# A change to a kernel

A Trainium2 kernel in Tile. Each change is traced through the code before it is run; then its result is given, and at the end why.

## The inputs

From the reference program:

~~~python
D_MODEL = 1024
BATCH = 1
SEQ = 2048
DEPTH = 1
DEC_BATCH = 1
DEC_SEQ = 32
PAST_LEN = 256
CHUNK = 64
BAND_CHUNKS = 8
A_WINDOW = BAND_CHUNKS * CHUNK
N_HEADS_A = 8
HEAD_DIM_A = 64
WIDTH_A = N_HEADS_A * HEAD_DIM_A
REL_CLIP = 256
N_HEADS_B = 4
KEY_DIM_B = 64
VAL_DIM_B = 128
WIDTH_BK = N_HEADS_B * KEY_DIM_B
WIDTH_BV = N_HEADS_B * VAL_DIM_B
GATE_RANK = 16
GATE_TAU = 16.0
GLA_BLOCK = 16
N_MEM = 256
N_HEADS_MEM = 4
HEAD_DIM_MEM = D_MODEL // N_HEADS_MEM
D_FF = -(-(8 * D_MODEL) // (3 * 256)) * 256
MIX_WIDTH = WIDTH_A + WIDTH_BV
IN_SIZES = (WIDTH_A, WIDTH_A, WIDTH_A, WIDTH_BK, WIDTH_BK, WIDTH_BV, GATE_RANK, WIDTH_BV)
IN_OFFSETS = tuple(int(v) for v in np.cumsum(IN_SIZES)[:-1])
IN_WIDTH = sum(IN_SIZES)
EPS = 1e-6
kernel_name = "hybrid_chunkband_gla_stream_step"
_drawn_inputs = setup_inputs
def setup_inputs(seed: int = 0) -> dict:
    key = jax.random.key(seed)
    ks = iter(jax.random.split(key, 40))
    nrm = lambda shape, scale: jax.random.normal(next(ks), shape, jnp.float32) * scale
    gain = lambda shape: 1.0 + nrm(shape, 0.05)
    a_keep = min(A_WINDOW, PAST_LEN)
    L = DEPTH
    return {
        "x_prompt": nrm((BATCH, SEQ, D_MODEL), 1.0),
        "x_sample": nrm((DEC_BATCH, DEC_SEQ, D_MODEL), 1.0),
        "mem_prompt": nrm((BATCH, N_MEM, D_MODEL), 1.0),
        "cache_a_k": nrm((L, DEC_BATCH, a_keep, N_HEADS_A, HEAD_DIM_A), 1.0),
        "cache_a_v": nrm((L, DEC_BATCH, a_keep, N_HEADS_A, HEAD_DIM_A), 1.0),
        "state_gla": nrm((L, DEC_BATCH, N_HEADS_B, KEY_DIM_B, VAL_DIM_B), 1.0),
        "cache_mem_k": nrm((L, DEC_BATCH, N_MEM, N_HEADS_MEM, HEAD_DIM_MEM), 1.0),
        "cache_mem_v": nrm((L, DEC_BATCH, N_MEM, N_HEADS_MEM, HEAD_DIM_MEM), 1.0),
        "g_pre_mix": gain((L, D_MODEL)),
        "w_in": nrm((L, D_MODEL, IN_WIDTH), D_MODEL ** -0.5),
        "rel_bias": nrm((L, N_HEADS_A, 2 * REL_CLIP + 1), 0.2),
        "w_alpha2": nrm((L, GATE_RANK, WIDTH_BK), GATE_RANK ** -0.5),
        "b_alpha": nrm((L, WIDTH_BK), 0.1),
        "g_gla_out": gain((L, WIDTH_BV)),
        "w_o": nrm((L, MIX_WIDTH, D_MODEL), MIX_WIDTH ** -0.5),
        "g_post_mix": gain((L, D_MODEL)),
        "g_pre_mem": gain((L, D_MODEL)),
        "g_mem": gain((L, D_MODEL)),
        "w_mq": nrm((L, D_MODEL, D_MODEL), D_MODEL ** -0.5),
        "w_mk": nrm((L, D_MODEL, D_MODEL), D_MODEL ** -0.5),
        "w_mv": nrm((L, D_MODEL, D_MODEL), D_MODEL ** -0.5),
        "w_mo": nrm((L, D_MODEL, D_MODEL), D_MODEL ** -0.5),
        "g_post_mem": gain((L, D_MODEL)),
        "g_pre_ffn": gain((L, D_MODEL)),
        "w_ffn_gate": nrm((L, D_MODEL, D_FF), D_MODEL ** -0.5),
        "w_ffn_up": nrm((L, D_MODEL, D_FF), D_MODEL ** -0.5),
        "w_ffn_down": nrm((L, D_FF, D_MODEL), D_FF ** -0.5),
        "g_post_ffn": gain((L, D_MODEL)),
    }
def setup_inputs(seed=0):
    import zlib
    import numpy as np
    out = dict(_drawn_inputs(seed))
    spreads = {}
    factors = {}
    for name, (base, spread) in spreads.items():
        noise = np.random.default_rng([zlib.crc32(name.encode()), seed]).standard_normal(out[name].shape)
        drawn = base * np.exp(spread * noise) if base else spread * noise
        out[name] = __import__('jax').numpy.asarray(drawn.astype(out[name].dtype))
    for name, factor in factors.items():
        out[name] = (out[name] * factor).astype(out[name].dtype)
    return out
~~~

## The kernel

This version passes the check below. Parts that the changes do not touch are left out, as marked.

~~~python
from contextlib import ExitStack
from functools import partial
import concourse.bass as bass
import concourse.tile as tile
from concourse import mybir
from concourse._compat import with_exitstack
F32 = mybir.dt.float32
F32R = mybir.dt.float32r
AF = mybir.ActivationFunctionType
ALU = mybir.AluOpType
AX = mybir.AxisListType
PSUM = bass.MemoryType.PSUM
DRAM = bass.MemoryType.DRAM
P = 128
D = 1024
KT = D // P
# ... lines 17 to 26 left out
def even_split(total, cap):
    n = -(-total // cap)
    base = (total // n) // 2 * 2
    out = [base] * n
    left = total - base * n
    i = 0
    while left > 0:
        out[i] += 2
        left -= 2
# ... lines 36 to 39 left out
        self.tc, self.eng, self.on, self.last = tc, eng, False, None
# ... lines 41 to 53 left out
def encoder_step(ctx, tc, ins, outs):
    nc = tc.nc
    ACT, DVE, POOL, SP = nc.scalar, nc.vector, nc.gpsimd, nc.sync
# ... lines 57 to 59 left out
    dpool = ctx.enter_context(tc.tile_pool(name="dpool", bufs=1, space=DRAM))
    RW = dict(reuse_waits="tile")
# ... lines 62 to 71 left out
    def load_gain(gname):
        gt = cpool.tile([P, KT], F32, name=gname)
# ... lines 74 to 77 left out
    def split(hi, lo, src, lo_eng=None):
        ACT.copy(hi, src)
        if lo_eng is None:
            flip[0] += 1
            lo_eng = lo_set[0][flip[0] % len(lo_set[0])]
        lo_eng.tensor_tensor(out=lo, in0=src, in1=hi.bitcast(F32), op=ALU.subtract)
    def rstd_of(pool, ps_ap, n, count, name, bufs=2):
# ... lines 85 to 88 left out
    def norm_fm(pool, pspool, xs, n, name, tag="dense", rbufs=2):
        acc = pool.tile([P, n], F32, tag="nacc", name=name + "_acc")
        for k in range(KT):
# ... lines 92 to 97 left out
        ps = pspool.tile([P, 512], F32, tag=tag, name=name + "_ps")
        PE.matmul(ps[:, :n], lhsT=ones, rhs=acc, start=True, stop=True)
        return rstd_of(pool, ps[:, :n], n, D, name + "_r", rbufs)
    def apply_split(pool, xs, g, r, n, dst, name):
        for k in range(KT):
# ... lines 103 to 105 left out
            split(hi, lo, hf, POOL)
    def w_piece(wp, src, name, lo_eng=None):
        kk, m = src.shape[1], src.shape[2]
        with tc.high_priority(offset=PRI):
            raw = wp.tile([P, 544], F32, tag="wraw", name=name + "_r")[:, : kk * m].rearrange("p (k m) -> p k m", k=kk)
            SP.dma_start(raw, src)
            w = wp.tile([P, 2, 544], F32R, tag="wsp", name=name + "_s")
            hi = w[:, 0, : kk * m].rearrange("p (k m) -> p k m", k=kk)
            lo = w[:, 1, : kk * m].rearrange("p (k m) -> p k m", k=kk)
            split(hi, lo, raw, lo_eng)
        return hi, lo
    def load_w(wp, src, c0, width, name, lo_eng=None):
        kk = 544 // max(width, 128)
        res = []
        for k0 in range(0, KT, kk):
# ... lines 121 to 124 left out
    def mm3(ps, parts, first=True, last=True, skip=False):
# ... lines 126 to 130 left out
    def weave(*lists, lead=1.0):
        todo = [((i + 0.5) / len(items) * (1.0 if li else lead), li, i, it) for li, items in enumerate(lists) for i, it in enumerate(items)]
        return [it for *_, it in sorted(todo, key=lambda x: x[:3])]
    PB = [(0, 256), (512, 384), (1280, 400)]
    PBLK = [(s, 2 * h) for s, h in PB]
    BLK = [(0, 512), (512, 512), (1024, 512), (1536, 544)]
    NB = len(BLK)
# ... lines 138 to 148 left out
    h1d = [dpool.tile([D, n], F32, name=f"h1d{b}") for b, (_, n) in enumerate(BLK)]
    mkd = dpool.tile([D, NMEM], F32, name="mkd")
    mvd = dpool.tile([NMEM, D], F32, name="mvd")
    CB = [(i * 416, 416) for i in range(5)]
# ... lines 153 to 164 left out
    HK = KT // 2
# ... lines 166 to 201 left out
    with ExitStack() as ph:
        def pool(name, bufs, **kw):
            return ph.enter_context(tc.tile_pool(name=name, bufs=bufs, **RW, **kw))
# ... lines 205 to 211 left out
        py = pool("ppy", 3, space=PSUM)
# ... lines 213 to 230 left out
                        rst["ps", c] = pt.tile([P, 512], F32, tag="pt", name=f"xn{b}_{c}")
# ... lines 232 to 264 left out
        def operands(b, raw):
            h = PB[b][1]
            ops, tail = [], None
            if b == len(PB) - 1:
                tail = kp.tile([P, 2, KT, 32], F32R, name="tail")
                for (kh, c), r in raw.items():
                    t = tail[:, :, kh * HK : kh * HK + HK, c * 16 : c * 16 + 16]
                    split(t[:, 0], t[:, 1], r[:, :, h - 16 : h], DVE)
            def put(v, eng):
                m_ = mps[len(ops)].tile([P, 2, HK, 400], F32R, tag="mov", name=f"mi{b}_{len(ops)}")
                split(m_[:, 0, :, :h], m_[:, 1, :, :h], v, eng)
                ops.append((m_[:, 0, :, :h], m_[:, 1, :, :h]))
# ... lines 277 to 279 left out
            return wp.tile([P, WCH], F32, tag="wraw", name=name, bufs=4)
        def wsplit(v, name):
            kk, m = v.shape[1], v.shape[2]
            w = wp.tile([P, 2, WCH // 2], F32R, tag="wsp", name=name)[:, :, : kk * m].rearrange("p e (k m) -> p e k m", k=kk)
            split(w[:, 0], w[:, 1], v)
# ... lines 285 to 295 left out
        def weights_tm(col, low, name, tail):
            W = 264 if low else 256
            ops, extra = [], []
            with tc.high_priority(offset=PRI):
                raws = []
                for kq in range(2):
                    raw = []
                    for kh in range(2):
                        r = wtile(f"{name}_r{kh}{kq}")[:, : 4 * W].rearrange("p (k a m) -> p k a m", k=2, a=2)
# ... lines 305 to 325 left out
            Y = py.tile([P, 512], F32, tag="py", name=name + "_Y")[:, :h]
            Z = py.tile([P, 512], F32, tag="py", name=name + "_Z")[:, :h]
# ... lines 328 to 342 left out
        def tm_unit(b, ops, tail, col, low, dst, name):
            s, h = PB[b]
            W = 264 if low else 256
            nt = h // P
            w, extra = weights_tm(col, low, name, tail is not None)
            st = [stage(f"{name}_st{c}")[:, : nt * 2 * W].rearrange("p (t a m) -> p t a m", t=nt, a=2) for c in range(2)]
            cp = [cpp.tile([P, 800], F32, tag="cp", name=f"{name}_c{i}")[:, : nt * W].rearrange("p (t m) -> p t m", t=nt) for i in range(3)]
            bank = lambda p_, tag, nm: [p_.tile([P, 512], F32, tag=tag, name=f"{name}_{nm}{t}")[:, :W] for t in range(nt)]
            def prod(ps, i, t, first):
                mm3(ps, [((ops[i][0][:, k, t * P : t * P + P], ops[i][1][:, k, t * P : t * P + P]), tuple(x[:, k % 2] for x in w[i][k // 2])) for k in range(HK)], first, True, not first)
            def tail_prod(ps, ww, kh):
                mm3(ps[:32, :W], [((tail[:, 0, kh * HK + k], tail[:, 1, kh * HK + k]), tuple(x[:, k % 2] for x in ww[k // 2])) for k in range(HK)], kh == 0, True, kh == 1)
# ... lines 355 to 401 left out
            if tail is not None:
                sl = cpp.tile([P, 800], F32, tag="cp", name=name + "_tail")[:32, : 2 * W].rearrange("p (a m) -> p a m", a=2)
                for a in range(2):
                    ACT.copy(sl[:, a], T[a][:32, :W])
# ... lines 406 to 426 left out
        def keys(b, ops, u):
# ... lines 428 to 431 left out
            for a in range(2):
                c = 2 * u + a
                split(hi[:, a], lo[:, a], st[:, a])
# ... lines 435 to 467 left out
        def bias_head(h):
            fl = fls.pop(h)
            nb = fl[:, 640:1280]
            for j in range(2):
                ps = pt.tile([P, 512], F32, tag="pt", name=f"flp{h}_{j}")
                PE.matmul(ps[:, :320], lhsT=anti, rhs=fl[:, j * 320 : j * 320 + 320], start=True, stop=True)
                ACT.mul(nb[:, j * 320 : j * 320 + 320], ps[:, :320], -1.0)
            DVE.memset(nb[0:64, 576:640], BIG)
            DVE.memset(nb[64:128, 0:64], BIG)
            SP.dma_start(nbd[h], nb)
        items, raw = quarters(0, True)
        with tc.high_priority(offset=2 * PRI):
            for it in items:
                it()
        for b in range(len(PB)):
            ops, tail = operands(b, raw)
            units = [partial(tm_unit, b, ops, tail, 1024, True, vad[b], f"wva{b}")]
            units += [partial(queries, b, ops, u) for u in range(2)] + [partial(keys, b, ops, u) for u in range(2)]
            units += [partial(gla_qk, b, ops, 1536, qbd, 0.125, f"wqb{b}"), partial(gla_qk, b, ops, 1792, kbd, None, f"wkb{b}")]
            units += [partial(gates, b, ops, u) for u in range(2)]
            units += [partial(tm_unit, b, ops, tail, 2048, False, vbd[b], f"wvb{b}")]
            extra = []
            if b == 0:
                extra += [partial(load_gain, g) for g in ("g_post_mix", "g_pre_mem", "g_mem", "g_post_mem", "g_pre_ffn", "g_post_ffn")]
            if b == 1:
                extra += [bias_rows] + [f for h in range(HA) for f in (partial(bias_load, h), partial(bias_head, h))]
            if b + 1 < len(PB):
                items, raw = quarters(b + 1)
                extra += items
            for it in units[:1] + weave(units[1:-1], extra) + units[-1:]:
                it()
        SP.dma_start(outs["av_t"], vad[-1][256:])
    lo_set[0] = [POOL, DVE, POOL]
    wph = ctx.enter_context(ExitStack())
    wp = wph.enter_context(tc.tile_pool(name="wpool", bufs=4, **RW))
    with ExitStack() as ph:
        def pool(name, bufs, **kw):
            return ph.enter_context(tc.tile_pool(name=name, bufs=bufs, **RW, **kw))
        lp = pool("al", 2)
        kp = pool("ac", 1)
        up = pool("au", 4)
# ... lines 509 to 515 stand in the diff
        pm = pool("apm", 2, space=PSUM)
        pd = pool("apd", 1, space=PSUM)
        def xtile(name):
            return xp.tile([P, 1088], F32, tag="xw", name=name)
        rs = {}
        def stats(src, n, name):
            acc = kp.tile([P, 544], F32, tag="rs", name=name + "_r")[:, :n]
            rs[name] = acc
            def part(k):
                raw = sp.tile([P, 544], F32, tag="hr", name=f"{name}_x{k}")[:, :n]
                SP.dma_start(raw, src[k * P : (k + 1) * P, :])
                if k == 0:
                    ACT.activation(acc, raw, AF.Square)
                else:
                    sq = sp.tile([P, 544], F32, tag="st", name=f"{name}_sq{k}")[:, :n]
                    ACT.activation(sq, raw, AF.Square)
                    (POOL if k % 2 else DVE).tensor_tensor(out=acc, in0=acc, in1=sq, op=ALU.add)
                if k == KT - 1:
                    c0 = 0
                    for ci, cn in enumerate(even_split(n, 512)):
                        ps = pm.tile([P, 512], F32, tag="gla", name=f"{name}_n{ci}")
                        PE.matmul(ps[:, :cn], lhsT=ones, rhs=acc[:, c0 : c0 + cn], start=True, stop=True)
                        ACT.activation(acc[:, c0 : c0 + cn], ps[:, :cn], AF.Ln, bias=eps_t, scale=1.0 / D)
                        c0 += cn
                    ACT.activation(acc, acc, AF.Exp, scale=-0.5)
            return [partial(part, k) for k in range(KT)]
        def scaled(raw, src, k, g, r):
            SP.dma_start(raw, src[k * P : (k + 1) * P, :])
            if g is not None:
                DVE.scalar_tensor_tensor(out=raw, in0=raw, scalar=gains[g][:, k : k + 1], in1=r, op0=ALU.mult, op1=ALU.mult)
        def load_mov(src, n, name, order=range(KT), g=None, r=None):
            mv = {}
            for k in order:
                raw = sp.tile([P, 544], F32, tag="hr", name=f"{name}_r{k}")[:, :n]
                scaled(raw, src, k, g, r)
                m_ = mp.tile([P, 2, 544], F32R, tag="mov", name=f"{name}_{k}")
                split(m_[:, 0, :n], m_[:, 1, :n], raw)
                mv[k] = m_
            return mv
        def split_k(ks, kraw):
            for e in range(2):
                own, oth = slice(e * 64, e * 64 + 64), slice(64 - e * 64, 128 - e * 64)
                ACT.copy(ks[own, e], kraw[own])
                DVE.tensor_tensor(out=ks[oth, e], in0=kraw[own], in1=ks[own, e].bitcast(F32), op=ALU.subtract)
# ... lines 560 to 593 left out
        def load_q(t, n, c, name):
            (b, lo, hi, _), = pieces(PBLK, t, t + n)
            qd = lp.tile([P, 2, 256], F32R, tag="qd", name=name)
# ... lines 597 to 603 left out
        def scores(ps_out, qd, ql, ks, e, q0, nq, k0, ncol):
            for i, q in enumerate((qd, ql)):
                PE.matmul(ps_out, lhsT=q[:, e, q0 : q0 + nq], rhs=ks[:, e, k0 : k0 + ncol], start=i == 0, stop=i == 1)
# ... lines 607 to 625 left out
        def band_group(t0, c):
            tk0 = max(0, t0 - 4)
            g = {}
            def load():
                g["q"] = load_q(t0 * P, 256, c, f"q{t0}_{c}")
                ks = g["ks"] = lp.tile([P, 2, 768], F32R, tag="ks", name=f"ks{t0}_{c}")
                v = g["v"] = lp.tile([P, 6, P], F32, tag="v", name=f"v{t0}_{c}")
                for b, lo, hi, off in pieces(PBLK, tk0 * P, (t0 + 2) * P):
                    SP.dma_start(ks[:, :, off : off + hi - lo].bitcast(F32), kad[b][c][:, :, lo:hi])
                    SP.dma_start(v[:, off // P : (off + hi - lo) // P, :], vad[b][lo:hi, c * P : c * P + P].rearrange("(j p) d -> p j d", p=P))
                if t0 % 4 == 0:
                    nbs[c] = lp.tile([P, 2, 640], F32, tag="nb", name=f"nb{t0}_{c}")
                    SP.dma_start(nbs[c], nbd[2 * c : 2 * c + 2].rearrange("h p j -> p h j"))
                g["nb"] = nbs[c]
                g["osb"] = lp.tile([P, 256], F32, tag="osb", name=f"o{t0}_{c}", bufs=1)
            def unit(tt, e):
# ... lines 642 to 648 left out
                def first():
# ... lines 650 to 652 left out
                    for j in range(nh):
                        ps = pb.tile([P, 512], F32, tag="band", name=f"s{t}_{h}_{j}")
                        scores(ps[:, :w], *g["q"], g["ks"], e, tt * P, P, k0 + j * w, w)
                        halves.append(ps[:, :w])
                    u["pr"] = soft_unit(halves, g["nb"][:, e, 640 - ncol : 640], P, ncol, f"u{t}_{h}", POOL if e else DVE)
# ... lines 658 to 671 left out
        def band_sample(c):
# ... lines 673 to 675 left out
            def load():
                g["q"] = load_q(TP, TS, c, f"sq_{c}")
                ks = g["ks"] = lp.tile([P, 2, 768], F32R, tag="ks", name=f"sks_{c}")
                kc = up.tile([P, 640], F32, tag="sb", name=f"kc_{c}")[:, :NMEM]
                SP.dma_start(kc, ins["cache_k_t"][c * P : (c + 1) * P, :])
                split_k(ks[:, :, :NMEM], kc)
                SP.dma_start(ks[:, :, NMEM:NK].bitcast(F32), kad[bl][c][:, :, n0 : n0 + TS])
                v = g["v"] = lp.tile([P, 6, P], F32, tag="v", name=f"sv_{c}")
                SP.dma_start(v[:, 0:2, :], ins["cache_a_v"][0, 0].rearrange("(j p) h d -> p j (h d)", p=P)[:, :, c * P : (c + 1) * P])
                SP.dma_start(v[:TS, 2, :], vad[bl][n0 : n0 + TS, c * P : c * P + P])
                nb = g["nb"] = lp.tile([P, 2, 640], F32, tag="nb", name=f"snb_{c}")
                SP.dma_start(nb[:TS, :, :NK], nbd[2 * c : 2 * c + 2, :TS, 256 : 256 + NK].rearrange("h p j -> p h j"))
                g["osb"] = lp.tile([P, 256], F32, tag="osb", name=f"so_{c}", bufs=1)
            def unit(e):
                h = 2 * c + e
                u = {}
                def first():
                    ps = pb.tile([P, 512], F32, tag="band", name=f"ss_{h}")
                    scores(ps[:TS, :NK], *g["q"], g["ks"], e, 0, TS, 0, NK)
                    u["pr"] = soft_unit([ps[:TS, :NK]], g["nb"][:TS, e, :NK], TS, NK, f"su_{h}", DVE)
# ... lines 696 to 713 left out
        def gla_tile(tk, n, st, name):
            (b, lo, hi, _), = pieces(PBLK, tk, tk + n)
            ga = gp.tile([32, P], F32, tag="ga", name=name + "_ga", bufs=2)
            POOL.memset(ga, 1.0)
            SP.dma_start(ga[:16, :n], glow[b][:, lo:hi])
            kq = gp.tile([P, 2, 2, P], F32, tag="kq", name=name + "_kq", bufs=2)
# ... lines 720 to 722 left out
            v = gp.tile([P, 512], F32, tag="gv", name=name + "_v", bufs=2)
            SP.dma_start(v[:n], vbd[b][lo:hi])
            sg = gp.tile([P, 4, P], F32, tag="sg", name=name + "_sg", bufs=2)
# ... lines 726 to 730 left out
            la = gp.tile([P, 2, 256], F32, tag="la", name=name + "_la")
            laR = gp.tile([P, 2, 256], F32R, tag="laR", name=name + "_laR", bufs=2)
# ... lines 733 to 737 left out
            split(laR[:n, 0], laR[:n, 1], la[:n, 0], DVE)
# ... lines 739 to 742 left out
            for f in range(2):
                W = gp.tile([P, 9, P], F32, tag="W", name=f"{name}_W{f}", bufs=2)
                for i0, cnt in ((0, 4), (4, 4), (8, 1)) if n == P else ((0, 8),):
# ... lines 746 to 749 left out
                    ACT.activation(W[:, i0 : i0 + cnt, :n], ev, AF.Exp, scale=1.0 / 16.0)
                for l in range(l0, 8):
# ... lines 752 to 754 left out
                    wl = W[:, l, :n].rearrange("p (b s i) -> p s b i", s=2, i=h)
                    DVE.tensor_tensor(out=wl, in0=wl, in1=both, op=ALU.mult)
                cq = gp.tile([P, P], F32, tag="cq", name=f"{name}_cq{f}", bufs=2)
                POOL.tensor_tensor(out=cq[:, :n], in0=W[:, 0, :n], in1=kq[:, f, 1, :n], op=ALU.mult)
                POOL.tensor_tensor(out=W[:, i_suf, :n], in0=W[:, i_suf, :n], in1=kq[:, f, 0, :n], op=ALU.mult)
                Ws.append(W)
                cqs.append(cq)
                yield
            for f in range(2):
                W = Ws[f]
                for e in range(2):
# ... lines 766 to 768 left out
                    ms = gp.tile([P, 7, 64], F32, tag="ms", name=f"{name}_ms{h}")
                    sps = pm.tile([P, 8, 64], F32, tag="gla", name=f"{name}_s{h}")
                    at = at_p[h]
                    if n == P:
                        PE.matmul(sps[0:64, 7, :], lhsT=W[rs, 1, 0:64], rhs=W[rs, 1, 64:128], start=True, stop=True)
                        for li in range(7):
                            for bk in (slice(0, 64), slice(64, 128)):
                                lh, rh = (W[rs, 2 + li, bk], W[rs, 2 + li, bk]) if li < 6 else (kf[:, bk], qf[:, bk])
# ... lines 777 to 784 left out
                    else:
                        for li in range(6):
                            lh, rh = (W[rs, 3 + li, :n], W[rs, 3 + li, :n]) if li < 5 else (kf[:, :n], qf[:, :n])
# ... lines 788 to 794 left out
            kd = gp.tile([P, 2, P], F32, tag="kd", name=f"{name}_kd")
# ... lines 796 to 802 left out
            ob = gp.tile([P, 4, P], F32, tag="ob", name=name + "_ob")
            sm = gp.tile([P, 8], F32, tag="sm", name=name + "_sm")
# ... lines 805 to 821 left out
            for h in range(4):
                PE.transpose(tts[:, h, :n], ob[:n, h], ident[:n, :n])
            obT = gp.tile([P, 4, P], F32, tag="obT", name=name + "_obT")
            DVE.tensor_tensor(out=obT[:, :, :n], in0=tts[:, :, :n], in1=sg[:, :, :n], op=ALU.mult)
            SP.dma_start(od[b][512:1024, lo:hi].rearrange("(h p) n -> p h n", p=P), obT[:, :, :n])
        def states_out():
            for e in range(2):
                SP.dma_start(outs["gla_p"][0, 0].rearrange("(f e) d v -> e d f v", f=2)[e], state[e * 64 : e * 64 + 64, :, e, :])
                SP.dma_start(outs["gla_s"][0, 0].rearrange("(f e) d v -> e d f v", f=2)[e], state_s[e * 64 : e * 64 + 64, :, e, :])
        def mm3_steps(ps, parts, size=8):
            seq = [x for (lh, ll), (rh, rl) in parts for x in ((lh, rh), (lh, rl), (ll, rh))]
            for i, (a, b) in enumerate(seq):
                PE.matmul(ps, lhsT=a, rhs=b, start=i == 0, stop=i == len(seq) - 1)
                if i % size == size - 1 and i < len(seq) - 1:
                    yield
        def out_proj(b):
            s, n = BLK[b]
            chunks = even_split(n, 512)
            mv, y, ys, accs = {}, [], [], []
            order = (4, 5, 6, 7, 0, 1, 2, 3)
            def first():
                mv.update(load_mov(od[b], n, f"om{b}", order))
                y.extend(xtile(f"y1_{b}_{j}")[:, : 2 * n].rearrange("p (k n) -> p k n", k=2) for j in range(4))
                ys.extend(y[k // 2][:, k % 2] for k in range(KT))
                accs.append(xtile(f"acc1_{b}")[:, : 2 * n].rearrange("p (k n) -> p k n", k=2))
            def square(k, name):
                if k == 0:
                    ACT.activation(accs[0][:, 0], ys[0], AF.Square)
                else:
                    sq = sp.tile([P, 544], F32, tag="st", name=f"{name}_{b}_{k}")[:, :n]
                    ACT.activation(sq, ys[k], AF.Square)
                    DVE.tensor_tensor(out=accs[0][:, 0], in0=accs[0][:, 0], in1=sq, op=ALU.add)
            def rstd(name):
                acc, c0 = accs[0], 0
                for ci, cn in enumerate(chunks):
                    ps = pm.tile([P, 512], F32, tag="gla", name=f"{name}_{b}_ps{ci}")
                    PE.matmul(ps[:, :cn], lhsT=ones, rhs=acc[:, 0, c0 : c0 + cn], start=True, stop=True)
                    ACT.activation(acc[:, 1, c0 : c0 + cn], ps[:, :cn], AF.Ln, bias=eps_t, scale=1.0 / D)
                    c0 += cn
                ACT.activation(acc[:, 1], acc[:, 1], AF.Exp, scale=-0.5)
            def tile_m(m):
# ... lines 863 to 869 stand in the diff
                    if ci < len(chunks) - 1:
                        yield
                square(m, "sqa")
            def resid(j):
                acc = accs[0]
                for k in (2 * j, 2 * j + 1):
                    xr = sp.tile([P, 544], F32, tag="hr", name=f"x0r{b}_{k}")[:, :n]
                    SP.dma_start(xr, xt_in[k * P : (k + 1) * P, s : s + n])
                    DVE.scalar_tensor_tensor(out=ys[k], in0=ys[k], scalar=gains["g_post_mix"][:, k : k + 1], in1=acc[:, 1], op0=ALU.mult, op1=ALU.mult)
                    POOL.tensor_tensor(out=ys[k], in0=ys[k], in1=xr, op=ALU.add)
                    SP.dma_start(x1d[b][k * P : (k + 1) * P, :], ys[k])
                    square(k, "sqb")
            def scale(j):
                acc = accs[0]
                for k in (2 * j, 2 * j + 1):
                    DVE.scalar_tensor_tensor(out=ys[k], in0=ys[k], scalar=gains["g_pre_mem"][:, k : k + 1], in1=acc[:, 1], op0=ALU.mult, op1=ALU.mult)
                    SP.dma_start(h1d[b][k * P : (k + 1) * P, :], ys[k])
            fin = [partial(rstd, "sqa")] + [partial(resid, j) for j in range(4)] + [partial(rstd, "sqb")] + [partial(scale, j) for j in range(4)]
            return [first], [partial(tile_m, m) for m in range(KT)], fin
        def mem_kv():
            mv = []
            def first(tag):
                mv.clear()
                for k2 in range(KT // 2):
                    m_ = mp.tile([P, 2, 544], F32R, tag="mov", name=f"mm{tag}_{k2}")
                    for j in range(2):
                        raw = sp.tile([P, 544], F32, tag="hr", name=f"mm{tag}_r{k2}_{j}")[:, :NMEM]
                        scaled(raw, ins["mem_t"], 2 * k2 + j, "g_mem", rs["hm"])
                        v = m_[:, :, j * NMEM : (j + 1) * NMEM]
                        split(v[:, 0], v[:, 1], raw)
                        mv.append(v)
            def key(m):
                w = load_w(wp, ins["w_mk"][0], m * P, P, f"wmk{m}")
                ps = pd.tile([P, 512], F32, tag="dense", name=f"mkps{m}")
                yield from mm3_steps(ps[:, :NMEM], [(w[k], (mv[k][:, 0, :NMEM], mv[k][:, 1, :NMEM])) for k in range(KT)], 12)
                kf = sp.tile([P, 544], F32, tag="st", name=f"mkf{m}")
                DVE.tensor_copy(kf[:, :NMEM], ps[:, :NMEM])
                SP.dma_start(mkd[m * P : (m + 1) * P, :], kf[:, :NMEM])
                SP.dma_start(outs["mk_t"][m * P : (m + 1) * P, :], kf[:, :NMEM])
            def value(g4):
                w = load_w(wp, ins["w_mv"][0], g4 * 256, 256, f"wmv{g4}")
                for tt in range(2):
                    ps = pd.tile([P, 512], F32, tag="dense", name=f"mvps{g4}_{tt}")
                    yield from mm3_steps(ps[:, :256], [((mv[k][:, 0, tt * P : (tt + 1) * P], mv[k][:, 1, tt * P : (tt + 1) * P]), w[k]) for k in range(KT)], 12)
                    vf = sp.tile([P, 272], F32, tag="stt", name=f"mvf{g4}_{tt}")[:, :256]
                    DVE.tensor_copy(vf, ps[:, :256])
                    SP.dma_start(mvd[tt * P : (tt + 1) * P, g4 * 256 : (g4 + 1) * 256], vf)
                    SP.dma_start(outs["mem_v"][0, 0].rearrange("t h d -> t (h d)")[tt * P : (tt + 1) * P, g4 * 256 : (g4 + 1) * 256], vf)
                    if tt == 0:
                        yield
            return [partial(first, 0)] + [partial(key, m) for m in range(KT)], [partial(first, 1)] + [partial(value, g) for g in range(4)]
        def mem_q0():
# ... lines 922 to 931 stand in the diff
                SP.dma_start(qmd[0][m * P : (m + 1) * P, :], qf)
            return [first] + [partial(query, m) for m in range(KT)]
        gla_consts()
        for it in stats(ins["mem_t"], NMEM, "hm"):
            it()
        def steps(items):
            for it in items:
                r = it()
                if r is not None:
                    yield from r
                yield
        def take_steps(gen, n):
            for _ in range(n):
                next(gen, None)
        LAG = 2
        units, starts, loads = [], [], {}
        for b in range(NB):
            starts.append(len(units))
            t0 = BLK[b][0] // P
            groups = [band_group(t0 + 2 * (i % 2), i // 2) for i in range(8)]
            if b == NB - 1:
                for c in range(4):
                    groups.insert(2 + 3 * c, band_sample(c))
            for load, us in groups:
                loads[len(units)] = load
                units += us
        total = len(units)
        tiles = [gla_tile(t * P, P, state, f"g{t}") for t in range(TP // P)]
        tiles.insert(13, gla_tile(TP, TS, state_s, "gs"))
        next(tiles[0])
        order = []
        for i in range(len(tiles)):
            order += [i] * 7
            if i + 1 < len(tiles):
                order += [i + 1]
            order += [i] * 2
# ... lines 968 to 974 stand in the diff
        done, glad = 0, 0
        for i in range(total + LAG):
            b = max(j for j in range(NB) if starts[j] <= min(i, total - 1))
            off, left = i - starts[b], ends[b] - i
            if i + 1 in loads:
                loads.pop(i + 1)()
            if i < total:
                units[i][0]()
            if i >= LAG:
                units[i - LAG][1]()
            gen, n = dense[b]
            if off == 2 and b:
                take_steps(gen, 1)
            if off >= (5 if b > 1 else 3):
                k = -(-n // max(1, left))
                take_steps(gen, k)
                dense[b] = gen, n - k
            if i >= LAG:
                units[i - LAG][2]()
            if b > 1 and off < 5:
                for it in outp[b - 2][2][2 * off : 2 * off + 2]:
                    it()
            want = -(-len(order) * (i + 1) // total)
            while glad < min(want, len(order)):
                next(tiles[order[glad]], None)
                glad += 1
        for t in tiles:
            for _ in t:
                pass
        for gen, _ in dense:
# ... lines 1005 to 1014 stand in the diff
        hp = ph.enter_context(tc.tile_pool(name="bh", bufs=3, **RW))
        kv = ph.enter_context(tc.tile_pool(name="bkv", bufs=1, **RW))
        sp = ph.enter_context(tc.tile_pool(name="bs", bufs=2, **RW))
        mpa = ph.enter_context(tc.tile_pool(name="bma", bufs=6, **RW))
        mpb = ph.enter_context(tc.tile_pool(name="bmb", bufs=4, **RW))
        xp1 = ph.enter_context(tc.tile_pool(name="bx1", bufs=8, **RW))
        mp = ph.enter_context(tc.tile_pool(name="bmo", bufs=9, **RW))
        np_ = ph.enter_context(tc.tile_pool(name="bn", bufs=2, **RW))
        xps = [ph.enter_context(tc.tile_pool(name="bx0", bufs=8, **RW)), xp1]
        pd = ph.enter_context(tc.tile_pool(name="bpd", bufs=3, space=PSUM, **RW))
        pt = ph.enter_context(tc.tile_pool(name="bpt", bufs=1, space=PSUM, **RW))
        ps_ = ph.enter_context(tc.tile_pool(name="bps", bufs=2, space=PSUM, **RW))
        pv_ = ph.enter_context(tc.tile_pool(name="bpv", bufs=1, space=PSUM, **RW))
        pn = ph.enter_context(tc.tile_pool(name="bpn", bufs=1, space=PSUM, **RW))
        kTp = kv.tile([P, 2, KT, NMEM], F32R, name="kTp")
        vTp = kv.tile([P, 2, 2, D], F32R, name="vTp")
        def load_kv():
            for q in range(4):
                raw = sp.tile([P, 2, NMEM], F32, tag="kvr", name=f"kr{q}", bufs=3)
                SP.dma_start(raw, mkd[q * 256 : (q + 1) * 256, :].rearrange("(m p) n -> p m n", p=P))
                split(kTp[:, 0, 2 * q : 2 * q + 2], kTp[:, 1, 2 * q : 2 * q + 2], raw)
            for q in range(4):
                raw = sp.tile([P, 2, NMEM], F32, tag="kvr", name=f"vr{q}", bufs=3)
                SP.dma_start(raw, mvd[:, q * 256 : (q + 1) * 256].rearrange("(t p) n -> p t n", p=P))
                split(vTp[:, 0, :, q * 256 : (q + 1) * 256], vTp[:, 1, :, q * 256 : (q + 1) * 256], raw)
        def mem_h(b):
            s, n = CB[b]
            mv = []
            for k in range(KT):
                raw = hp.tile([P, 416], F32, tag="hr", name=f"h1_{b}_{k}")
                for bb, lo, hi, off in pieces(BLK, s, s + n):
                    SP.dma_start(raw[:, off : off + hi - lo], h1d[bb][k * P : (k + 1) * P, lo:hi])
                m_ = (mpa if k < 5 else mpb).tile([P, 2, 416], F32R, tag="mov", name=f"m2_{b}_{k}")
                split(m_[:, 0], m_[:, 1], raw)
                mv.append(m_)
            return mv
        def mem_q(b, mv, m):
            w = load_w(wp, ins["w_mq"][0], m * P, P, f"wmq{b}_{m}")
            ps = pd.tile([P, 512], F32, tag="dense", name=f"mqps{b}_{m}")
            mm3(ps[:, : CB[b][1]], [(w[k], (mv[k][:, 0], mv[k][:, 1])) for k in range(KT)])
            qo = sp.tile([P, 416], F32, tag="qo", name=f"qo{b}_{m}", bufs=1)
            ACT.mul(qo, ps[:, : CB[b][1]], 0.0625)
            SP.dma_start(qmd[b][m * P : (m + 1) * P, :], qo)
        def mem_attn(b):
# ... lines 1059 to 1065 left out
            def queries(h):
                q2 = []
                qfs = []
                for m in (2 * h, 2 * h + 1):
                    qf = sp.tile([P, 416], F32, tag="qf", name=f"qf{b}_{m}", bufs=3)
                    SP.dma_start(qf, qmd[b][m * P : (m + 1) * P, :])
                    q_ = sp.tile([P, 2, 416], F32R, tag="qsp", name=f"q2{b}_{m}", bufs=4)
                    split(q_[:, 0], q_[:, 1], qf, DVE)
# ... lines 1074 to 1076 left out
            def head(h, q2, qfs):
                if npr < n:
                    vs = sp.tile([P, 2, NMEM], F32, tag="kvr", name=f"vs{h}", bufs=3)
                    SP.dma_start(vs, ins["cache_mem_v"][0, 0].rearrange("(j p) h d -> p j h d", p=P)[:, :, h, :])
                    ksT = sp.tile([P, 2, NMEM], F32, tag="kvr", name=f"ksT{h}", bufs=3)
                    SP.dma_start(ksT, ins["cache_mk_t"][h * 256 : h * 256 + 256, :].rearrange("(j p) n -> p j n", p=P))
                prT = sp.tile([P, 2, 416], F32, tag="prT", name=f"prT{b}_{h}")
                for qi, (q0, nq, who) in enumerate(qt):
                    ps = ps_.tile([P, 512], F32, tag="sc", name=f"ms{b}_{h}_{qi}")
                    if who == "p":
                        mm3(ps[:nq, :NMEM], [((q2[j][:, 0, q0 : q0 + nq], q2[j][:, 1, q0 : q0 + nq]), (kTp[:, 0, 2 * h + j], kTp[:, 1, 2 * h + j])) for j in range(2)])
                    else:
                        for j in range(2):
                            PE.matmul(ps[:nq, :NMEM], lhsT=qfs[j][:, q0 : q0 + nq], rhs=ksT[:, j], start=j == 0, stop=j == 1)
                    st = sp.tile([P, 4], F32, tag="st4", name=f"mst{b}_{h}_{qi}", bufs=4)
                    DVE.tensor_reduce(out=st[:nq, 0:1], in_=ps[:nq, :NMEM], axis=AX.X, op=ALU.max, negate=True)
                    pr = sp.tile([P, NMEM], F32, tag="mpr", name=f"mpr{b}_{h}_{qi}", bufs=3)
# ... lines 1094 to 1099 left out
                    ACT.copy(prT[:, :, q0 : q0 + nq], pp[:, :2, :nq])
                prR = sp.tile([P, 2, 2, 416], F32R, tag="prR", name=f"prR{b}_{h}", bufs=1)
                split(prR[:, 0], prR[:, 1], prT, DVE)
                for j in range(2):
# ... lines 1104 to 1109 left out
                    m_ = ((mpa if len(mo) < 5 else mpb) if b == len(CB) - 1 else mp).tile([P, 2, 416], F32R, tag="mov", name=f"mo{b}_{h}_{j}")
                    ACT.copy(m_[:, 0], ps[:, :n])
                    DVE.tensor_tensor(out=m_[:, 1], in0=ps[:, :n], in1=m_[:, 0].bitcast(F32), op=ALU.subtract)
                    mo.append(m_)
            return mo, [lambda h=h: head(h, *queries(h)) for h in range(4)]
        def mem_out(b, mo):
            s, n = CB[b]
            y = []
            def tile_m(m):
                w = load_w(wp, ins["w_mo"][0], m * P, P, f"wmo{b}_{m}")
                ps = pd.tile([P, 512], F32, tag="dense", name=f"mops{b}_{m}")
                mm3(ps[:, :n], [(w[k], (mo[k][:, 0], mo[k][:, 1])) for k in range(KT)])
# ... lines 1122 to 1124 left out
            return [partial(tile_m, m) for m in range(KT)] + [partial(mem_fin, b, y)]
        def mem_fin(b, y):
            s, n = CB[b]
            last = b == len(CB) - 1
            with tc.high_priority(offset=2 * PRI if last else 0):
                r = norm_fm(np_, pn, y, n, f"n3_{b}")
                for k in range(KT):
                    xr = np_.tile([P, 416], F32, tag="xr", name=f"xr{b}_{k}")
                    for bb, lo, hi, off in pieces(BLK, s, s + n):
                        SP.dma_start(xr[:, off : off + hi - lo], x1d[bb][k * P : (k + 1) * P, lo:hi])
# ... lines 1135 to 1138 left out
                for k in range(KT):
# ... lines 1140 to 1142 left out
        mv = mem_h(1)
        out = []
        for b in range(len(CB)):
            mo, heads = mem_attn(b)
            fill = [partial(mem_q, b + 1, mv, m) for m in range(KT)] if b + 1 < len(CB) else out
            for it in weave(heads, fill, lead=QLEAD):
                it()
            if b + 2 < len(CB):
                mv = mem_h(b + 2)
            out = mem_out(b, mo)
            if b != len(CB) - 2:
                for it in out:
                    it()
# ... lines 1156 to 1158 left out
    with ExitStack() as ph:
        def pool(name, bufs):
            return ph.enter_context(tc.tile_pool(name=name, bufs=bufs, **RW))
        mps = {i: pool(f"cm{i}", 1) for i in (5, 6)}
        gp = pool("cg", 4)
        wp = pool("cw", 4)
        uu = pool("cu", UB)
        sp = pool("cs", 4)
        mps.update({i: pool(f"cm{i}", 1) for i in (4, 0, 1, 2, 3)})
# ... lines 1168 to 1170 left out
        pd = ph.enter_context(tc.tile_pool(name="cpd", bufs=6, space=PSUM, **RW))
        pt = ph.enter_context(tc.tile_pool(name="cpt", bufs=1, space=PSUM, **RW))
        pn = ph.enter_context(tc.tile_pool(name="cpn", bufs=1, space=PSUM, **RW))
        def stage(name):
            return gp.tile([P, HK, 348], F32, tag="stage", name=name)
        def ffn_raw(b):
            s, n = CF[b]
            raw = {}
            for kh, c in ((0, 0), (0, 1), (1, 1), (1, 0)):
                r = stage(f"hr{b}_{kh}{c}")
                for bb, lo, hi, off in pieces(CB, s + c * n, s + c * n + n):
                    SP.dma_start(r[:, :, off : off + hi - lo], h2d[bb][kh * 512 : kh * 512 + 512, lo:hi].rearrange("(k p) n -> p k n", p=P))
                raw[kh, c] = r[:, :, :n]
            return raw
        def ffn_ops(b, raw):
            n = CF[b][1]
            ops = []
            def put(src, eng):
                m_ = mps[len(ops)].tile([P, 2, HK, 348], F32R, tag="mov", name=f"mf{b}_{len(ops)}")
                split(m_[:, 0, :, :n], m_[:, 1, :, :n], src, eng)
                ops.append((m_[:, 0, :, :n], m_[:, 1, :, :n]))
            seven_mov(raw, put)
            return ops
        def unit_w(src, g, name):
            with tc.high_priority(offset=PRI):
                raw = []
                for kh in range(2):
                    r = wp.tile([P, HK, 2, P], F32, tag="wraw", name=f"{name}_r{kh}", bufs=WRB)
# ... lines 1199 to 1201 left out
                def put(q):
                    w = wp.tile([P, 2, HK, P], F32R, tag="wsp", name=f"{name}_s{len(ops)}", bufs=WSB)
                    split(w[:, 0], w[:, 1], raw[q])
# ... lines 1205 to 1211 left out
        def unit(w, m, n, name, dst):
            X, Y, Z = (pd.tile([P, 512], F32, tag="dense", name=f"{name}_{c}")[:, :n] for c in "XYZ")
            cp = [small(sp, "cp", f"{name}_c{i}", 4)[:, :n] for i in range(3)]
# ... lines 1215 to 1230 left out
        for b, (s, n) in enumerate(CF):
            ssqs, silu = {}, []
            acc = [xp.tile([P, KT, 348], F32, tag="acc", name=f"acc{b}_{ci}") for ci in range(2)]
            def gate_up(g, own=False):
                sg = {q: small(sp, "sg", f"sg{b}_{g}_{q[0]}{q[1]}", SGB)[:, :n] for q in QS}
# ... lines 1236 to 1240 left out
                u = [(gp if own else uu).tile([P, 2, 2, 348], F32R, tag="stage" if own else "u", name=f"u{b}_{g}_{j}") for j in range(2)]
                for q in QS:
                    DVE.tensor_tensor(out=sg[q], in0=sg[q], in1=up[q], op=ALU.mult)
                    ut = u[q[0]][:, :, q[1], :n]
                    split(ut[:, 0], ut[:, 1], sg[q], POOL)
                return u
            def down_w(f):
                row = []
                with tc.high_priority(offset=PRI):
                    raw_d = wp.tile([P, KT, P], F32, tag="wraw", name=f"wd{b}_{f}_r", bufs=WRB)
                    SP.dma_start(raw_d, ins["w_ffn_down"][0][f * P : (f + 1) * P, :].rearrange("p (k m) -> p k m", k=KT))
                    for q in range(2):
                        w = wp.tile([P, 2, HK, P], F32R, tag="wsp", name=f"wd{b}_{f}_{q}", bufs=WSB)
                        split(w[:, 0], w[:, 1], raw_d[:, q * HK : q * HK + HK])
                        row += [(w[:, 0, i], w[:, 1, i]) for i in range(HK)]
                return row
            def square(ci, m):
                if m == 0:
                    ssqs[ci] = small(np_, "nacc", f"ssq{b}_{ci}", 2)[:, :n]
                    ACT.activation(ssqs[ci], acc[ci][:, m, :n], AF.Square)
                else:
                    sq = small(np_, "nsq", f"sq{b}_{ci}_{m}", 1)[:, :n]
                    ACT.activation(sq, acc[ci][:, m, :n], AF.Square)
                    add(DVE, ssqs[ci], ssqs[ci], sq)
            def down(gs, us, cis=(1, 0), dn=None):
                dn = dn or [down_w(2 * g + j) for g in gs for j in range(2)]
                us = [ut for u in us for ut in u]
                for ci in cis:
                    for m in range(KT):
                        ps = pd.tile([P, 512], F32, tag="dense", name=f"pdn{b}_{gs[0]}_{m}_{ci}")
                        mm3(ps[:, :n], [(row[m], (ut[:, 0, ci, :n], ut[:, 1, ci, :n])) for row, ut in zip(dn, us)])
                        if gs[0] == 0:
                            DVE.tensor_copy(acc[ci][:, m, :n], ps[:, :n])
                        else:
                            add(DVE, acc[ci][:, m, :n], acc[ci][:, m, :n], ps[:, :n])
                        if gs[-1] == NF // 2 - 1:
                            square(ci, m)
                            if last and ci == 0:
                                ACT.mul(acc[ci][:, m, :n], acc[ci][:, m, :n], gains["g_post_ffn"][:, m : m + 1])
# ... lines 1280 to 1282 left out
            def load_x2(dst, kh, c0):
                for bb, lo, hi, off in pieces(CB, s + c0, s + c0 + n):
                    SP.dma_start(dst[:, :, off : off + hi - lo], x2d[bb][kh * 512 : kh * 512 + 512, lo:hi].rearrange("(k p) n -> p k n", p=P))
            def spare(i, name):
                return mps[i].tile([P, KT, 348], F32, tag="mov", name=name)
            def finish(ci, xrs):
                a = acc[ci]
                psn = pn.tile([P, 512], F32, tag="dense", name=f"n5_{b}_{ci}_ps")
                PE.matmul(psn[:, :n], lhsT=ones, rhs=ssqs[ci], start=True, stop=True)
                r = rstd_of(np_, psn[:, :n], n, D, f"n5_{b}_{ci}_r", 1)
                for kh in range(2):
                    xr = xrs(kh)
                    load_x2(xr, kh, ci * n)
# ... lines 1296 to 1299 left out
                    c0 = s + ci * n - (TL if last else 0)
                    SP.dma_start(outs["y_t"][kh * 512 : kh * 512 + 512, c0 : c0 + n].rearrange("(k p) n -> p k n", p=P), a[:, kh * HK : kh * HK + HK, :n])
            def residual_rows(ci):
                xr = spare(0, "xrl")
                for kh in range(2):
                    load_x2(xr[:, kh * HK : kh * HK + HK], kh, ci * n)
                res = []
                for i, (t, tn, _) in enumerate(rows(ci * n)):
# ... lines 1308 to 1315 left out
            def finish_rows(ci, xts):
                rw = rows(ci * n)
                psn = pd.tile([P, 512], F32, tag="dense", name="nl_ps")
                for i, (t, tn, _) in enumerate(rw):
                    PE.matmul(psn[:tn, i : i + 1], lhsT=ssqs[ci][:, t : t + tn], rhs=ones[:, 0:1], start=True, stop=True)
# ... lines 1321 to 1325 left out
                for hh in range(2):
                    for i, (t, tn, _) in enumerate(rw):
                        pst[i, hh] = pd.tile([P, 4, P], F32, tag="dense", name=f"ytl{i}_{hh}")
                        for j in range(4):
                            PE.transpose(pst[i, hh][:tn, j, :], acc[ci][:, hh * 4 + j, t : t + tn], ident)
                for i, (t, tn, dst) in enumerate(rw):
# ... lines 1332 to 1334 left out
                    SP.dma_start(outs["y_l"][dst : dst + tn, :].rearrange("t (a b) -> t a b", a=KT), xts[i][:tn])
# ... lines 1336 to 1349 left out
            if not last:
                down([NF // 2 - 1], [held])
                for ci in (1, 0):
                    finish(ci, lambda kh: stage(f"x2r{b}_{ci}_{kh}"))
# ... lines 1354 to 1390 left out
def kernel(**inputs):
# ... lines 1392 to 1412 left out
    host.update(_constants(_np))
# ... lines 1414 to 1427 left out
~~~

## The check

Each version is built for the chip and then run in the instruction-level simulator with its race detector on. The run must end, and the outputs must be finite and agree with the reference within bounds. A version can fail by a data race, a semaphore race, a deadlock, NaN or inf, wrong values, a read of memory that it has not written, or a refusal by the build. The simulator fills memory that was never written with NaN and refuses most reads of bytes that still belong to an earlier tile. Tile gives a tile its slot at its first write; tiles of one tag take their slots in the order in which the code first writes them, while other ready work may be reordered; a deadlock over slots is found when the kernel is built. The race detector takes semaphore waits and drains, with what follows from them, as order. Queue order serves between TensorE's matmuls and transposes, except in the row-tile case below; on another engine it does not order a compute instruction's write after an earlier compute instruction's read, whatever the distance. It also counts as data races, when nothing orders them, two engines on one PSUM bank and 32-partition quadrant, reads included; two matmuls from different row tiles of one tiling mode into one bank and quadrant; and two Pool instructions in which different Q7 cores both read or both write the same 16 partitions, the cores being counted from each operand's start partition. A wait on an engine's compute instruction covers its earlier compute instructions. Most reads of SBUF or PSUM bytes last written under another tensor's name are refused, padding included.

## Change 1, to the kernel above

~~~diff
--- before.py
+++ after.py
@@ -509,7 +509,7 @@
         gp = pool("ag", 1)
         sp = pool("as", 2)
         xp = pool("ax", 5)
-        mp = pool("am", 9)
+        mp = pool("am", 10)
         pb = pool("apb", 2, space=PSUM)
         pq = pool("apq", 2, space=PSUM)
         po_ = pool("apo", 1, space=PSUM)
@@ -863,7 +863,7 @@
                 w = load_w(wp, ins["w_o"][0], m * P, P, f"wo{b}_{m}")
                 c0 = 0
                 for ci, cn in enumerate(chunks):
-                    ps = pd.tile([P, 512], F32, tag="dense", name=f"wops{b}_{m}_{ci}")
+                    ps = (pb if b == NB - 1 else pd).tile([P, 512], F32, tag="band" if b == NB - 1 else "dense", name=f"wops{b}_{m}_{ci}")
                     yield from mm3_steps(ps[:, :cn], [(w[k], (mv[k][:, 0, c0 : c0 + cn], mv[k][:, 1, c0 : c0 + cn])) for k in order], 8 if len(chunks) == 1 else 12)
                     (ACT.copy if m % 2 else DVE.tensor_copy)(ys[m][:, c0 : c0 + cn], ps[:, :cn])
                     c0 += cn
@@ -922,10 +922,17 @@
             n = CB[0][1]
             mv = {}
             def first():
-                mv.update(load_mov(h1d[0][:, :n], n, "hq0"))
+                room = [(lp, "ks", 768), (lp, "nb", 640), (gp, "W", 576), (mp, "mov", 544)]
+                for k in range(KT):
+                    pl, tag, w = room[k // 2]
+                    raw = sp.tile([P, 544], F32, tag="hr", name=f"hq0_r{k}")[:, :n]
+                    SP.dma_start(raw, h1d[0][k * P : (k + 1) * P, :n])
+                    kw = {"bufs": 2} if tag == "W" else {}
+                    m_ = mv[k] = pl.tile([P, 2, w], F32R, tag=tag, name=f"hq0_{k}", **kw)
+                    split(m_[:, 0, :n], m_[:, 1, :n], raw)
             def query(m):
                 w = load_w(wp, ins["w_mq"][0], m * P, P, f"wmq0_{m}")
-                ps = pd.tile([P, 512], F32, tag="dense", name=f"mqps0_{m}")
+                ps = (pd, pb, pb)[m % 3].tile([P, 512], F32, tag=("dense", "band", "band")[m % 3], name=f"mqps0_{m}")
                 yield from mm3_steps(ps[:, :n], [(w[k], (mv[k][:, 0, :n], mv[k][:, 1, :n])) for k in range(KT)])
                 qf = sp.tile([P, 544], F32, tag="st", name=f"qf0_{m}")[:, :n]
                 ACT.mul(qf, ps[:, :n], 0.0625)
@@ -968,7 +975,7 @@
         kv1, kv2 = mem_kv()
         outp = [out_proj(b) for b in range(NB)]
         q0 = mem_q0()
-        dense = [(steps(kv1 + kv2), 2 + 8 * 2 + 4 * 4), (steps(outp[0][0] + outp[0][1]), 25), (steps(outp[1][0] + outp[1][1]), 25), (steps(outp[2][0] + outp[2][1] + q0), 26 + 24)]
+        dense = [(steps(kv1 + kv2), 2 + 8 * 2 + 4 * 4), (steps(outp[0][0] + outp[0][1]), 25), (steps(outp[1][0] + outp[1][1]), 25), (steps(outp[2][0] + outp[2][1]), 25)]
         ends = starts[1:] + [total]
         PE.on = True
         loads.pop(0)()
@@ -1005,10 +1012,10 @@
             for _ in gen:
                 pass
         states_out()
-        for it in outp[2][2]:
-            it()
-        for _ in steps(outp[3][0] + outp[3][1] + outp[3][2]):
-            pass
+        q0[0]()
+        for it in weave(outp[3][0] + outp[3][1], outp[2][2]) + weave(q0[1:], outp[3][2], lead=0.5):
+            for _ in steps([it]):
+                pass
         PE.on = False
     lo_set[0] = [POOL, DVE]
     with ExitStack() as ph:
~~~

### Trace

1. The diff, in order.
   - `mp = pool("am", 10)`: tag "mov" goes from 9 to 10 slots of [P, 2, 544] F32R.
   - `wops3_*` moves from `pd` "dense" to `pb` "band" (PSUM, 2 slots).
   - `q0.first`: the eight operand pairs go to "ks" and "nb" (pool `lp`), "W" (`gp`, bufs 2) and "mov", two each.
   - `mqps0_m` rotates over `pd` and `pb`.
   - `dense[3]` loses `q0`, and its count becomes 25.
   - Tail: `q0[0]()` comes first, then a weave of `outp[3]` load and tiles with `outp[2][2]`, then a weave of the queries with `outp[3][2]`.

2. Space. "mov" grows by 2*544*4 = 4352 bytes per partition. The other widths are 2*768 for "ks" (equal to its existing [P, 2, 768]), 2*640 for "nb" (equal), and 2*576 = 1152 for "W" (equal to 9*128). These add nothing. The pool total rests on left-out lines and cannot be formed.

3. Do the new homes of `mv` hold bytes still in use? The last users of "ks" and "nb" are band units, all issued by `for i in range(total + LAG)`. "W" belongs to the gla tiles, drained by `for t in tiles`. Each tag gives two slots to two new tiles. Both halves `[:, 0, :n]` and `[:, 1, :n]`, n = 416, are written by `split` before `query` reads `:n` under the same name. The operands are SBUF F32R for the PE, as before.

4. Are `h1d[0][:, :n]` and its bytes ready? `h1d[0]` is stored by `scale` of `outp[0][2]`, run at b = 2 through `outp[b - 2][2]`. `BLK[0]` is 512 wide and 416 is inside it. The DRAM tile is tracked, so the load waits for the store.

5. "mov" slots in the tail. `om2_*` is last read by the matmuls of `outp[2][1]`, drained by `for gen, _ in dense`. Then `hq0_6`, `hq0_7` and the eight `om3_*` come to ten live tiles in ten slots. That count closes.

6. PSUM for `wops3`: `even_split(544, 512)` gives n = 2, base 272, so two chunks [272, 272]. Tile m takes two "band" tiles, each freed by its copy into `ys[m]`. Bands are over by then. A [P, 512] F32 tile is one bank, and 272 columns fit.

7. Order of the first weave. The list `outp[3][0] + outp[3][1]` has 9 items at (i+0.5)/9: first .056, tile_m(0) .167, tile_m(1) .278, tile_m(2) .389, up to tile_m(7) .944. `outp[2][2]` has 10 items: rstd sqa .05, resid(0) .15, resid(1) .25, resid(2) .35, resid(3) .45, rstd sqb .55, scale(0) .65, up to scale(3) .95. The code order is therefore rstd sqa, first(3), resid(0), tile_m(0), resid(1), tile_m(1), resid(2), tile_m(2), resid(3), tile_m(3), rstd sqb, tile_m(4), scale(0), and so on.

8. Who holds the "xw" slots? `xp = pool("ax", 5)` has one tag. Block 2 owns four `y1_2_j` and `acc1_2`: five live tiles. `y1_2_0` is last read by `scale(0)` (the DVE multiply in place and the store to `h1d[b]`), the other y tiles by scale(1) to scale(3), and `acc1_2` by scale(3). No slot comes free before scale(0). Before the change, `for it in outp[2][2]` ran wholly ahead of `outp[3]`, so block 3 found slots already due for release. Now tile_m(0) writes `ys[0]`, the first write of `y1_3_0`, before scale(0) in the code.

9. Is that alone a stall? `xtile` only names a tile, and a slot comes at the first write, `DVE.tensor_copy(ys[0][:, 0:272], ps)`. The scheduler may leave this copy unready and carry on with block 2's resid, rstd and scale, provided none of them depends on block 3. The "band" tiles stay full and PE work for tile_m(1) waits, yet `rstd` uses "gla" from `pm`, not "band". No cycle through PSUM so far. The weight slots (`wp`, 4 per tag) are not needed by block 2's finish either.

10. Shared scratch tags are next. "hr": the `om3` raws need "mov" slots, which step 5 gives, and then they are released; `x0r2_k` follows. That closes. "st": `square(k, name)` for k > 0 takes `sp.tile(..., tag="st")` in both blocks. By the order of step 7 the first writes on "st" are: sqb_2_1 (resid 0), sqb_2_2 and sqb_2_3 (resid 1), sqa_3_1 (tile_m(1)), sqb_2_4 and sqb_2_5 (resid 2), sqa_3_2 (tile_m(2)), sqb_2_6 and sqb_2_7 (resid 3).

11. Follow sqa_3_1. Its first write is `ACT.activation(sq, ys[k], AF.Square)` with k = 1, and `ys[1]` is the second half of `y1_3_0`. It needs the copies into `y1_3_0`, hence an "xw" slot, hence scale(0) of block 2 at the earliest.

12. Follow scale(0) of block 2. It reads `acc[:, 1]`, written by `rstd("sqb")`, whose matmul reads `acc[:, 0]` after all of sqb_2_1 to sqb_2_7 have been added. sqb_2_4 is a "st" tile written in code after sqa_3_1. Tiles of one tag are first written in the code's order, so sqb_2_4 may not overtake sqa_3_1, even with the second "st" slot empty.

13. The cycle: y1_3_0 copy → needs the release of a block-2 "xw" tile → scale(0) → rstd sqb → sqb_2_4 → must follow sqa_3_1 → reads `ys[1]` in y1_3_0. Could another slot break it? "xw" has exactly five, and every release lies behind rstd sqb. `acc1_3` also wants an "xw" slot at `square(0, "sqa")`, which only adds to the demand.

14. The second weave, briefly: `q0[1:]` with lead 0.5 against `outp[3][2]`. `qf0_m` shares "st", but its value comes from PSUM and `mv`, and `mv` does not wait on block 3's finish. Block 3 has its own five "xw" tiles and no later block asks for them. `mqps0_m` over "dense" and "band" is freed by `ACT.mul`. No second cycle shows here.

15. Weighing: the operand relocation, the bank rotation and the ten "mov" slots hold up. The 4352 bytes cannot be totalled and stay a small risk of a refusal. The certain fault is the cycle of step 13, built from printed lines only and present on every schedule that keeps per-tag order. The forecast is a slot deadlock reported while the kernel is built.

Verdict before the run: it deadlocks (chance of passing: 6 in 100).

### Result

The version deadlocked.

~~~text
DeadlockException: Deadlock detected!
Tile y1_3_0_15667 (needed by I-15721, InstTensorCopy from kernel.py::868) is waiting for a slot of tag 'xw' of pool 'ax' (bufs=5); all of that tag's slots are held by acc1_2_13111, y1_2_0_13107, y1_2_1_13108, y1_2_2_13109, y1_2_3_13110.
Tile wops3_1_0_15775 (needed by I-15776, InstMatmult from kernel.py::44) is waiting for a slot of tag 'band' of pool 'apb' (bufs=2); all of that tag's slots are held by wops3_0_0_15696, wops3_0_1_15722.
Tile wo3_3_0_s_15929 (needed by I-15930, InstTensorCopy from kernel.py::79) is waiting for a slot of tag 'wsp' of pool 'wpool' (bufs=4); all of that tag's slots are held by wo3_1_0_s_15767, wo3_1_4_s_15772, wo3_2_0_s_15848, wo3_2_4_s_15853.
Tile wo3_5_0_r_16065 (needed by I-16066, InstDMACopy from kernel.py::111) is waiting for a slot of tag 'wraw' of pool 'wpool' (bufs=4); all of that tag's slots are held by wo3_3_0_r_15927, wo3_3_4_r_15932, wo3_4_0_r_15996, wo3_4_4_r_16001.
Tile x0r3_2_16445 (needed by I-16446, InstDMACopy from kernel.py::877) is waiting for a slot of tag 'hr' of pool 'as' (bufs=2); all of that tag's slots are held by x0r3_0_16355, x0r3_1_16361.
If the tiles on a line above must be live at the same time, raise bufs= for their tag or give some of them another tag.
  line 1426, in kernel: with _tile.TileContext(nc, schedule_with_timeline_sim=True) as tc:
~~~

## Trying a fix

Step 13 found this fault. The message's first line shows `y1_3_0_15667` waiting on 'xw' (bufs=5), held by `acc1_2` and `y1_2_0` to `y1_2_3`. The repair here issues resid(3) of block 2 before tile_m(1) of block 3, so "st" writes follow their dependencies.

~~~diff
--- before.py
+++ after.py
@@ -1014,5 +1014,5 @@
         states_out()
         q0[0]()
-        for it in weave(outp[3][0] + outp[3][1], outp[2][2]) + weave(q0[1:], outp[3][2], lead=0.5):
+        for it in weave(outp[3][0], outp[2][2][:6]) + weave(outp[2][2][6:], outp[3][1], lead=0.5) + weave(q0[1:], outp[3][2], lead=0.5):
             for _ in steps([it]):
                 pass
~~~

All seven `sqb_2` tiles now take "st" before `sqa_3_1`, and scale(0) to scale(3), which take no scratch tile, free the five "xw" slots. Each scale is issued just before tile_m of the same number. The `om3` raws share "hr" with `x0r2` but wait on nothing in that finish, and ten "mov" tiles fit ten slots. The remaining risk is a fault, such as a race on the new operand homes, that the deadlock hid; that risk looks modest. Chance of passing: 85 in 100.

The patched version passed the check.

The run confirms that the reordered weave builds and passes; the patched version was not run on a chip. It cures the fault for the check and keeps the operand homes, the bank rotation and the weave of the queries with `outp[3][2]`. It gives up issuing `tile_m(0)` to `tile_m(3)` ahead of block 2's last `rstd`: only `outp[3][0]` now stands there, while the `scale` items alternate with the first four tiles. The clause that the `om3` raws wait on nothing in that finish was too strong: they are issued after `resid(1)`, so on "hr" they wait for the slots of `x0r2_2` and `x0r2_3`, which that item's last reads release. Those reads wait on nothing of block 3, so no cycle follows. No other place needs mending.

## Why change 1 failed

The check's slot rule decides: tiles of one tag are first written in the order of the code, so a write that waits for an old block's slot also holds back that block's own later writes on a shared tag. Before the change, `for it in outp[2][2]` ran whole ahead of `outp[3]`, so every block 2 write on "st" preceded block 3's.

On a chip. The build stops while the instructions are being ordered, so no program exists and nothing reaches a chip.

The trace in hindsight. The forecast was right. Steps 10 to 13 decided it, and step 8 named the five holders exactly. No line of the message names "st": the message lists tiles that find every slot held, and the "st" link comes from the printed code and the rule on first writes. Step 9's "No cycle through PSUM so far" passed over the PE wrapper, whose body is largely left out. If that wrapper keeps matmuls in code order, a second link through "band" is likely. The patched version issues block 2's last `rstd` before `tile_m(0)`, so its pass does not tell whether that link existed. Step 2's space doubt is settled: the patched version keeps ten "mov" slots. Steps 3 to 6 and 14 concern parts which that version also keeps.

To carry over. When a change interleaves one block's tail with the next block's start, list every tag that both use and check, in code order, whether a first write of the new block that waits, directly or through its inputs, for an old slot stands ahead of a first write on the same tag that the old block must make before it can release that slot.
